# A change to a kernel

A Trainium2 kernel in Tile for eight cores. Each change is traced through the code before it is run; then its result is given, and at the end why.

## The inputs

From the reference program:

~~~python
D_MODEL = 1024
BATCH = 1
SEQ = 128
DEPTH = 2
DEC_BATCH = 1
DEC_SEQ = 1024
PAST_LEN = 256
GRID_W = 64
N_EVEN = (DEPTH + 1) // 2
N_ODD = DEPTH // 2
A_WIDTH = D_MODEL // 2
HEAD_DIM = 64
N_HEADS_A = A_WIDTH // HEAD_DIM
WIN_H_MAX = 8
WIN_W = 16
B_WIDTH = D_MODEL - A_WIDTH
POOL_WINDOWS = (2, 4, 8, 16)
N_POOL = len(POOL_WINDOWS)
POOL_GROUP = B_WIDTH // N_POOL
C_WIDTH = D_MODEL
CONV_K = 31
D_FF = 2816
FFN_CONV_K = 3
N_MOD = 6
Q_BLOCK = 128
EPS = 1e-6
NEG_INF = -1e30
kernel_name = "hybrid_natten_pool_conformer_dit_step"
_drawn_inputs = setup_float32
def setup_float32(seed: int = 0) -> dict:
    key = jax.random.key(0)
    ks = jax.random.split(key, 32)
    f32 = jnp.float32
    def nrm(k, shape, s):
        return jax.random.normal(k, shape, f32) * s
    def gain(k, shape):
        return 1.0 + 0.02 * jax.random.normal(k, shape, f32)
    D = D_MODEL
    return {
        "x_prompt": nrm(ks[0], (BATCH, SEQ, D), 1.0),
        "x_sample": nrm(ks[1], (DEC_BATCH, DEC_SEQ, D), 1.0),
        "cache_k": nrm(ks[2], (DEC_BATCH, N_EVEN, PAST_LEN, N_HEADS_A, HEAD_DIM), 1.0),
        "cache_v": nrm(ks[3], (DEC_BATCH, N_EVEN, PAST_LEN, N_HEADS_A, HEAD_DIM), 1.0),
        "c": nrm(ks[4], (DEC_BATCH, D), 1.0),
        "c_ctx": nrm(ks[5], (D,), 1.0),
        "norm_mix": gain(ks[6], (DEPTH, D)),
        "norm_ffn": gain(ks[7], (DEPTH, D)),
        "w_mod": nrm(ks[8], (DEPTH, D, N_MOD * D), 0.5 * D ** -0.5),
        "b_mod": nrm(ks[9], (DEPTH, N_MOD * D), 0.02),
        "w_in_ab": nrm(ks[10], (N_EVEN, D, 3 * A_WIDTH + B_WIDTH), D ** -0.5),
        "q_gain": gain(ks[11], (N_EVEN, HEAD_DIM)),
        "k_gain": gain(ks[12], (N_EVEN, HEAD_DIM)),
        "rpb": nrm(ks[13], (N_EVEN, N_HEADS_A, 2 * WIN_H_MAX - 1, 2 * WIN_W - 1), 0.1),
        "pool_w": nrm(ks[14], (N_EVEN, N_POOL, POOL_GROUP, POOL_GROUP), POOL_GROUP ** -0.5),
        "pool_scale": gain(ks[15], (N_EVEN, B_WIDTH)),
        "w_out_ab": nrm(ks[16], (N_EVEN, A_WIDTH + B_WIDTH, D), (A_WIDTH + B_WIDTH) ** -0.5),
        "conv_pw1": nrm(ks[17], (N_ODD, D, 2 * C_WIDTH), D ** -0.5),
        "conv_dw": nrm(ks[18], (N_ODD, CONV_K, C_WIDTH), CONV_K ** -0.5),
        "conv_dw_b": nrm(ks[19], (N_ODD, C_WIDTH), 0.02),
        "conv_ln_g": gain(ks[20], (N_ODD, C_WIDTH)),
        "conv_ln_b": nrm(ks[21], (N_ODD, C_WIDTH), 0.02),
        "conv_pw2": nrm(ks[22], (N_ODD, C_WIDTH, D), C_WIDTH ** -0.5),
        "ffn_w_in": nrm(ks[23], (DEPTH, D, 2 * D_FF), D ** -0.5),
        "ffn_conv_w": nrm(ks[24], (DEPTH, FFN_CONV_K, 2 * D_FF), FFN_CONV_K ** -0.5),
        "ffn_conv_b": nrm(ks[25], (DEPTH, 2 * D_FF), 0.02),
        "ffn_w_out": nrm(ks[26], (DEPTH, D_FF, D), D_FF ** -0.5),
    }
def setup_float32(seed=0):
    import zlib
    import numpy as np
    out = dict(_drawn_inputs(seed))
    spreads = {}
    factors = {'cache_k': 16.342,
     'cache_v': 14.204,
     'norm_mix': 2.806,
     'norm_ffn': 6.423,
     'q_gain': 8.0,
     'k_gain': 9.862,
     'rpb': 64.0,
     'pool_scale': 8.0,
     'conv_dw_b': 24.15,
     'conv_ln_g': 200.0,
     'conv_ln_b': 191.179,
     'ffn_conv_b': 7.008}
    for name, (base, spread) in spreads.items():
        noise = np.random.default_rng([zlib.crc32(name.encode()), seed]).standard_normal(out[name].shape)
        drawn = base * np.exp(spread * noise) if base else spread * noise
        out[name] = __import__('jax').numpy.asarray(drawn.astype(out[name].dtype))
    for name, factor in factors.items():
        out[name] = (out[name] * factor).astype(out[name].dtype)
    return out
def setup_inputs():
    return {k: jnp.asarray(v).astype(jnp.bfloat16) for k, v in setup_float32(0).items()}
~~~

## The kernel

This version passes the check below. Parts that the changes do not touch are left out, as marked.

~~~python
import contextlib
import ml_dtypes
import numpy as np
from concourse import bass, mybir
from concourse.expressions import smax, smin
BF = mybir.dt.bfloat16
F32 = mybir.dt.float32
A = mybir.AluOpType
AF = mybir.ActivationFunctionType
ET = mybir.EngineType
G = [list(range(8))]
EPS = 1e-6
NEG = -1e30
W = 148
WI = 146
# ... lines 16 to 31 left out
def band_tables():
    tab = np.zeros((4, 128, 6, 128), np.float32)
    def window(n, w):
        m = np.zeros((n, n), np.float64)
        for t in range(n):
            lo = min(max(t - w // 2, 0), n - 1)
            hi = min(max(t - w // 2 + w - 1, 0), n - 1)
# ... lines 39 to 79 left out
def kernel(tc, ins, outs):
# ... lines 81 to 93 left out
    def dep(inst, name, sync=True):
        cls = mybir.DependencyClass.Sync if sync else mybir.DependencyClass.NoSync
        tc.add_manual_dep(inst, name, mybir.DependencyInfo(cls, mybir.DependencyReason.DATA), reason="order")
    with contextlib.ExitStack() as es:
        P1 = es.enter_context(tc.sbuf_pool(name="persist", bufs=1))
        RING = es.enter_context(tc.sbuf_pool(name="ring", bufs=21))
        WK = es.enter_context(tc.sbuf_pool(name="work", bufs=3))
        psum = {}
        def psum_phase(name, **bufs):
# ... lines 103 to 105 left out
            pool = psum["es"].enter_context(tc.psum_pool(name=name, bufs=8, reuse_waits="tile"))
            psum["pool"] = pool
            psum["bufs"] = bufs
        def mm(shape, dt=F32, tag="mm"):
            return psum["pool"].tile(shape, dt, tag=tag, name=tag, bufs=psum["bufs"][tag])
        def P(shape, dt, name, tag=None):
            return P1.tile(shape, dt, name=name, tag=tag or name)
# ... lines 113 to 117 left out
        gates = []
# ... lines 119 to 133 left out
        def kchunk(src2d, c0, k0=0, nk=8):
            def f(t):
                cols = slice(c0, c0 + 256) if isinstance(c0, int) else bass.ds(c0, 256)
                v = src2d[k0 * 128 : (k0 + nk) * 128, cols].rearrange("(k p) n -> p k n", p=128)
                yield t[:, 0:nk, :], v
            return wload(f)
        def mchunk(l, c0, parts=1):
# ... lines 141 to 146 left out
        def rowset(name, n):
            t = P([n, 128], BF, "row_" + name)
            state = [0]
            def add(eng, key, ap2d):
# ... lines 151 to 163 left out
        one = P([128, 1], F32, "one")
# ... lines 165 to 189 left out
        ident = cb[:, 0:128]
# ... lines 191 to 233 left out
        def warm(n, cols=512):
            p = mm([128, 512], tag="mm" if "mm" in psum["bufs"] else "op")
            for _ in range(n):
                nc.tensor.matmul(p[:, 0:cols], ones128, ones[:, 0:cols], start=True, stop=True)
        warm(8)
        pars = {}
        def transpose_rows(name, t):
            n = t.shape[0]
            p = mm([128, n], BF, tag="mm" if "mm" in psum["bufs"] else "tp")
            nc.tensor.transpose(p[:], t[:], ident[0:n, 0:n])
# ... lines 244 to 246 left out
        def pcol(key, i=0, n=1):
            name, r = rows[key]
            return pars[name][:, r + i : r + i + n]
        sc = P([128, 2], BF, "sc")
        ce = P([128, 2], F32, "ce")
        snd1 = P([128, 8, 2, WI], BF, "snd1", tag="snd1")
# ... lines 253 to 257 left out
        nc.vector.tensor_scalar(out=ce[:], in0=cc_[:], scalar1=-1.0, scalar2=40.0, op0=A.mult, op1=A.min)
        nc.scalar.activation(ce[:], ce[:], AF.Exp)
        nc.scalar.activation(ce[:], ce[:], AF.Ln, bias=one[:])
        nc.scalar.activation(ce[:], ce[:], AF.Exp, scale=-1.0)
# ... lines 262 to 264 left out
        nc.vector.tensor_tensor(out=sc[:], in0=ce[:], in1=cc_[:], op=A.mult)
        def modmm(ps, i0, t, n=16):
# ... lines 267 to 274 left out
        def modsum(dst, every, bias, between=lambda: None):
            n = dst.shape[1]
            nc.vector.tensor_reduce(
                out=dst.rearrange("p j t -> p (j t)"),
                in_=every[:].rearrange("p r j t -> p (j t) r"),
                axis=mybir.AxisListType.X,
                op=A.add,
            )
            between()
            nc.vector.tensor_tensor(out=dst, in0=dst, in1=bias.unsqueeze(2).broadcast_to([128, n, 2]), op=A.add)
        def coll(dst, src, **kw):
            with tc.collective(replica_groups=G, shared_outs=[dst], sems=1) as cc:
                inc = cc.remote_dma_broadcast_einops(dst, src, remote_sem=cc.sems[0], **kw)
                cc.wait_inc(cc.sems[0], inc, acquire=[dst])
        def gather(dst, src, pat):
            coll(dst[:], src[:], repeat=pat)
        def a2a(dst, src):
            coll(dst[:], src[:], rearrange="R p S f -> S p R f")
        mod = [P([128, 48, 2], F32, "mod0"), P([128, 48, 2], F32, "mod1")]
        def winc(part):
            return [kchunk(ins["w_in_ab"][0], part * 512 + c * 256) for c in range(2)]
        psm = mm([128, 16, 2])
# ... lines 297 to 301 left out
        gather(every0, mine0, "R p j t -> S p R j t")
        x0 = P([128, 8, W], F32, "x0", tag="xa")
        xps = [mm([128, 2, W]) for _ in range(4)]
# ... lines 305 to 314 left out
        sqs = [WK.tile([128, 2, W], BF, tag="sq2", name="sq2", bufs=4) for _ in range(4)]
        for squares, copies in (((0, 1), ()), ((), (2, 3)), ((2, 3), ()), ((), (0, 1))):
            for k2 in squares:
                nc.scalar.activation(sqs[k2][:], xps[k2][:], AF.Square, scale=1.0 / 32)
# ... lines 319 to 321 left out
        ssn = mm([128, W])
        for i in range(8):
            nc.tensor.matmul(ssn[:], ones128, sqs[i // 2][:, i % 2, :], start=(i == 0), stop=(i == 7))
        def rsq(dst, src, e=eps):
            n = src.shape[-1]
            t = WK.tile([128, 296], F32, tag="lnv", name="lnv", bufs=2)
            tv = t[:, 0:n]
            nc.scalar.activation(tv, src, AF.Ln, bias=e[:])
            return nc.scalar.activation(dst, tv, AF.Exp, scale=-0.5)
# ... lines 331 to 333 left out
        xr = P([128, 8, W], F32, "xr0", tag="xA")
        def xnorm(k2, eng):
            eng.tensor_tensor(
                out=xr[:, 2 * k2 : 2 * k2 + 2, :],
                in0=x0[:, 2 * k2 : 2 * k2 + 2, :],
                in1=rs0[:].unsqueeze(1).broadcast_to([128, 2, W]),
                op=A.mult,
# ... lines 341 to 347 stand in the diff
        modsum(mod[0][:, 0:16, :], every0, pcol("b_mod0", 0, 16), lambda: xnorm(1, nc.vector))
        xnorm(2, nc.vector)
        def mod_scale(l, chunk, gname, name):
            t = P([128, 8, 2], F32, name)
            g = pcol(gname, 8 * l, 8).unsqueeze(2).broadcast_to([128, 8, 2])
            nc.vector.scalar_tensor_tensor(
                out=t[:], in0=mod[l][:, 8 * chunk : 8 * chunk + 8, :], scalar=1.0, in1=g, op0=A.add, op1=A.mult
# ... lines 355 to 362 left out
        cx = slice(130, 147)
        h0f = P([128, 8, 17], F32, "h0f")
        nc.vector.tensor_tensor(out=h0f[:], in0=xr[:, :, cx], in1=ctx_bc(A0, 0), op=A.mult)
        nc.vector.tensor_tensor(out=h0[:, :, cx], in0=h0f[:], in1=ctx_bc(mod[0], 0), op=A.add)
        hc_w = nc.gpsimd.tensor_tensor(out=hf[:, :, cx], in0=h0f[:], in1=ctx_bc(mod[0], 0), op=A.add)
        for t, src in (
# ... lines 369 to 371 left out
        ):
            dep(nc.gpsimd.dma_start(out=t[:], in_=src).ins, hc_w.ins.name)
        sx = slice(1, 130)
        for k in range(8):
            a_, b_ = A0[:, k, 0:1], mod[0][:, k, 0:1]
            if k % 2:
                nc.scalar.activation(h0[:, k, sx], xr[:, k, sx], AF.Identity, bias=b_, scale=a_)
            else:
                nc.vector.tensor_scalar(out=h0[:, k, sx], in0=xr[:, k, sx], scalar1=a_, scalar2=b_, op0=A.mult, op1=A.add)
        for k in range(8):
            a_, b_ = A0[:, k, 0:1], mod[0][:, k, 0:1]
            if k in (1, 4, 7):
                nc.scalar.activation(hf[:, k, sx], xr[:, k, sx], AF.Identity, bias=b_, scale=a_)
            else:
                e = nc.gpsimd if k in (2, 5) else nc.vector
                e.tensor_scalar(out=hf[:, k, sx], in0=xr[:, k, sx], scalar1=a_, scalar2=b_, op0=A.mult, op1=A.add)
            nc.vector.tensor_tensor(out=h0l[:, k, 1:147], in0=hf[:, k, 1:147], in1=h0[:, k, 1:147], op=A.subtract)
        rcv1 = P([128, 8, 2, WI], BF, "rcv1", tag="rcv1")
        sndv = P([128, 8, WI], BF, "sndv")
        rcvv = P([128, 8, WI], BF, "rcvv")
        rcv2 = P([128, 8, W], BF, "rcv2", tag="rcv2")
        kvall = P([128, 8, 128], BF, "kvall")
        everyb = P([128, 8, 32, 2], F32, "everyb", tag="Bf")
        qg = P([128, 1], F32, "qg")
        kg = P([128, 1], F32, "kg")
        def proj(chunks, hs, mids=None):
            ps = [mm([128, 2, WI]) for _ in range(2)]
# ... lines 399 to 414 left out
        def head_sq(ps):
            sq = WK.tile([128, 2, WI], BF, tag="qsq", name="qsq", bufs=4)
            nc.scalar.activation(sq[:], ps[:], AF.Square)
            return sq
        def head_scale(sq):
            s2 = mm([128, 2 * WI])
            nc.tensor.matmul(s2[:], blk, sq[:].rearrange("p j w -> p (j w)"), start=True, stop=True)
            rr = WK.tile([128, 2, WI], F32, tag="qr", name="qr", bufs=3)
# ... lines 423 to 425 left out
        def slots(t, pair, e, a):
            v = t[:, 4 * pair : 4 * pair + 4].rearrange("p (t e) a w -> p t e a w", e=2)
            return v[:, :, e, a, :]
        def vslots(pair, e):
            return sndv[:, 4 * pair : 4 * pair + 4, :].rearrange("p (t e) w -> p t e w", e=2)[:, :, e, :]
        def k_out(pair, ps, rr):
            for e in range(2):
                o = 64 * e
                w = nc.vector.scalar_tensor_tensor(
                    out=slots(snd1, pair, e, 1)[0:64],
# ... lines 436 to 438 left out
                    op0=A.mult,
                    op1=A.mult,
                )
            return w
        qf = [WK.tile([128, 2, WI], F32, tag="qf", name="qf", bufs=2) for _ in range(2)]
        def q_scale(pair, ps, rr):
            nc.vector.scalar_tensor_tensor(out=qf[pair][:], in0=ps[:], scalar=qg[:], in1=rr[:], op0=A.mult, op1=A.mult)
        def q_hi(pair, copy):
            for e in range(2):
                o = 64 * e
                copy[e](slots(snd1, pair, e, 0)[o : o + 64], qf[pair][o : o + 64])
        def q_lo(pair):
            for e in range(2):
                o, u = 64 * e, 64 - 64 * e
                w = nc.vector.tensor_tensor(
                    out=slots(snd1, pair, e, 0)[u : u + 64],
                    in0=qf[pair][o : o + 64],
                    in1=slots(snd1, pair, e, 0)[o : o + 64],
                    op=A.subtract,
                )
            return w
        def one(w, hs, mids=None):
            ps = mm([128, 2, WI])
# ... lines 462 to 482 left out
        nc.vector.tensor_scalar(out=qg[:], in0=pcol("q_gain"), scalar1=1.0, scalar2=None, op0=A.mult)
        nc.vector.tensor_scalar(out=kg[:], in0=pcol("k_gain"), scalar1=8.0, scalar2=None, op0=A.mult)
        def k_fin():
            krr = [head_scale(q) for q in ksq]
            for pair in range(2):
# ... lines 488 to 494 stand in the diff
        q1 = one(winq[1], (h0, h0l), {5: [lambda: q_fin(0, q0, q0sq)]})
        q1sq = head_sq(q1)
        snd_w = []
        def bias_tables():
            for j0, n in ((0, 8), (8, 7)):
                pm = mm([128, 8, 64])
                nc.tensor.matmul(pm[:, 0:n, :], flip, mraw[:, j0 : j0 + n, :], start=True, stop=False)
                nc.tensor.matmul(
                    pm[:, 0:n, :], ident, vneg_t.unsqueeze(1).broadcast_to([128, n, 64]), start=False, stop=True
                )
                for e in range(2):
                    h0_, h1_ = 64 * e, 64 * e + 64
                    copy = nc.scalar.copy if e else nc.vector.tensor_copy
                    copy(mbig[h0_:h1_, j0 + e : j0 + e + n, :], pm[h0_:h1_, 0:n, :])
            nc.gpsimd.tensor_copy(mint[0:64, 0:8, :], mbig[0:64, 3:11, :])
            nc.gpsimd.tensor_copy(mint[64:128, 1:9, :], mbig[64:128, 4:12, :])
            p = mm([128, 2, 128], BF)
            for t in range(2):
                nc.tensor.transpose(p[:, t, :], kc_raw[:, t].rearrange("p e d -> p (e d)"), ident)
            nc.scalar.copy(kch[:], p[:])
        cB = es.enter_context(contextlib.ExitStack())
        cc = cB.enter_context(
            tc.collective(
                replica_groups=G, shared_outs=[rcv1[:], rcvv[:], everyb[:], kvall[:], rcv2[:]], sems=4
            )
        )
        vps = proj(winv, (h0,), {2: [lambda: snd_w.append(q_fin(1, q1, q1sq))]})
        inc = cc.remote_dma_broadcast_einops(
            rcv1[:].rearrange("p r a f -> p r (a f)"),
            snd1[:].rearrange("p r a f -> p r (a f)"),
            remote_sem=cc.sems[0],
            rearrange="R p S f -> S p R f",
# ... lines 527 to 533 stand in the diff
                copy = nc.scalar.copy if e else nc.vector.tensor_copy
                copy(vslots(pair, e)[64:128], ps[64 * e : 64 * e + 64])
        pps = proj(winp, (h0,))
        pts = []
        for pair, ps in enumerate(pps):
# ... lines 539 to 544 stand in the diff
                nc.tensor.matmul(p2[:, j, :], poolw[:, 2 * pair + j, :], pt[:, j, :], start=True, stop=True)
            for j in range(2):
                t = 2 * pair + j
                for e in range(2):
                    o = 64 * e
                    dst, src, sc_ = vslots(pair, e)[0:64, j, :], p2[o : o + 64, j, :], pcol("pool_scale", t)[o : o + 64]
                    if pair:
# ... lines 552 to 562 stand in the diff
        woutc = []
        def woutchunk(c0):
            def f(t):
                v = ins["w_out_ab"][0, :, c0 : c0 + 256].rearrange("(w k p) n -> w p k n", w=2, p=64)
                yield t[0:64, :, :], v[0]
                yield t[64:128, :, :], v[1]
            return wload(f)
        for c in range(4):
            woutc.append(woutchunk(c * 256))
        for r0, r1 in ((0, 4), (4, 8)):
            nc.vector.tensor_copy(rcv1[64:128, r0:r1, 1, :], rcv1[0:64, r0:r1, 1, :])
        kk = rcv1[:, :, 1, :]
        qc = P([128, 8, 16], BF, "qc")
        kc = P([64, 8, 16], BF, "kc")
        vp = P([128, 8, 16], BF, "vp")
        nc.gpsimd.tensor_copy(qc[:], rcv1[:, :, 0, 130:146])
        nc.gpsimd.tensor_copy(kc[:], rcv1[0:64, :, 1, 130:146])
        nc.gpsimd.tensor_copy(vp[:], rcvv[:, :, 130:146])
        snd2 = P([128, 8, W], BF, "snd2", tag="snd2")
        for c0, c1 in ((0, 1), (129, 131), (147, 148)):
            nc.vector.memset(snd2[:, :, c0:c1], 0.0)
        vt = P([128, 9, 192], BF, "vt", tag="gt")
        nc.gpsimd.memset(vt[:, :, 128:192], 1.0)
        def blk_info(c):
            if c == 8:
                return None, 0, 0, 0, 128
            s0 = min(max(2 * c - 4, 0), 8) // 2
            interior = 2 <= c <= 5
            nk = 576 if interior else 512
            j0 = 0 if interior else 2 * s0 - 2 * c + 7
            return interior, s0, nk, j0, nk + 256
        def scores(c):
            interior, s0, nk, jb, tot = blk_info(c)
            sp = mm([128, 1024], tag="big")
# ... lines 597 to 602 left out
            q = rcv1[:, c, 0, 0:128]
            nc.tensor.matmul(sp[:, 0:512], ident, btab[:, jb : jb + 8, :], start=True, stop=False)
            nc.tensor.matmul(sp[:, 0:512], q, kk[:, s0 : s0 + 4, 0:128], start=False, stop=True)
            if interior:
                nc.tensor.matmul(sp[:, 512:576], ident, btab[:, 8, :], start=True, stop=False)
                nc.tensor.matmul(sp[:, 512:576], q, kk[:, s0 + 4, 0:64], start=False, stop=True)
            nc.tensor.matmul(sp[:, nk:tot], q, kch[:].rearrange("p t n -> p (t n)"), start=True, stop=True)
            return sp
        def rowmax(c, sp):
            nmx = WK.tile([128, 1], F32, tag="nmx", name="nmx")
            nc.vector.tensor_reduce(
                out=nmx[:], in_=sp[:, 0 : blk_info(c)[4]], axis=mybir.AxisListType.X, op=A.max, negate=True
            )
            return nmx
        def expo(c, sp, nmx):
            tot = blk_info(c)[4]
            pe = WK.tile([128, 832], BF, tag="pe", name="pe")
            nc.scalar.activation(pe[:, 0:tot], sp[:, 0:tot], AF.Exp, bias=nmx[:])
            return pe
        def pieces(c):
            interior, s0, nk, jb, tot = blk_info(c)
            if c == 8:
                return [(0, 128, vt[:, 8, 64:192])]
            out = [(i * 128, 128, vt[:, s0 + i, 64:192]) for i in range(4)]
            out += [(nk + 128 * t, 128, vcr[:, t, :]) for t in range(2)]
            if interior:
                out.append((512, 64, vt[0:64, s0 + 4, 64:192]))
            return out
        def transposes(c, pe):
            pc = pieces(c)
            n = len(pc)
            tp = mm([128, 7, 128], BF, "tp")
            for i, (o, m, _) in enumerate(pc):
                nc.tensor.transpose(tp[:, i, :], pe[:, o : o + 128], ident)
            return tp, n
        def spread(a, copy):
            tp, n = a
            pT = WK.tile([128, 7, 128], BF, tag="pT", name="pT", bufs=3)
            copy(pT[:, 0:n, :], tp[:, 0:n, :])
            return pT
        def weighted(c, pT, op):
            pc = pieces(c)
            for i, (o, m, v) in enumerate(pc):
                nc.tensor.matmul(op, v, pT[0:m, i, :], start=(i == 0), stop=(i == len(pc) - 1))
        def finish(op, dst):
            k = op.shape[1]
            ln = WK.tile([128, 2, 128], F32, tag="dln", name="dln", bufs=2)
            nc.scalar.activation(ln[64:128, 0:k], op[64:128], AF.Ln)
            den = WK.tile([64, 2, 128], F32, tag="den", name="den", bufs=2)
            nc.scalar.activation(den[:, 0:k], ln[64:128, 0:k], AF.Exp, scale=-1.0)
            o, r = op[0:64], den[:, 0:k]
            if dst.shape[-1] == 16:
                o = o.rearrange("p k (r c) -> p (k r) c", c=16)
                r = r.rearrange("p k (r c) -> p (k r) c", c=16)
            return nc.vector.tensor_tensor(out=dst, in0=o, in1=r, op=A.mult)
        def pooled(b0, b1, p):
            for b in range(b0, b1):
                if b == 8:
                    terms = [(8, 5)]
                elif b == 0:
                    terms = [(0, 3), (1, 2)]
                elif b == 7:
# ... lines 665 to 667 left out
                for i, (sb, bt) in enumerate(terms):
                    nc.tensor.matmul(
                        p[:, b - b0, :], vt[:, sb, 0:64], band[:, bt, :], start=(i == 0), stop=(i == len(terms) - 1)
                    )
        def values(c0, c1, copy):
            p = mm([128, 4, 128], BF, "tp")
            for b in range(c0, c1):
                src = rcvv[:, b, 0:128] if b < 8 else vp[:].rearrange("p r c -> p (r c)")
                nc.tensor.transpose(p[:, b - c0, :], src, ident)
            copy(vt[:, c0:c1, 0:128], p[:, 0 : c1 - c0, :])
        kvo = P([128, 128], BF, "kvo")
        sp, nm, pe_, pT, op = {}, {}, {}, {}, {}
        warm(2)
# ... lines 681 to 685 left out
        psb = mm([128, 32, 2], tag="op")
        modmm(psb, 0, wmb[0])
        for i in range(9):
# ... lines 689 to 691 left out
            tp = transposes(i, pe_[i])
            if i + 1 < 9:
                pe_[i + 1] = expo(i + 1, sp[i + 1], nm[i + 1])
            pT[i] = spread(tp, nc.scalar.copy if i in (1, 4, 7) else nc.vector.tensor_copy)
            if i == 0:
                values(0, 4, nc.vector.tensor_copy)
            if i == 1:
                values(4, 8, nc.scalar.copy)
            if i == 1:
# ... lines 701 to 719 stand in the diff
            for c in (i - 1,) if i < 8 else (7, 8):
                if c < 0:
                    continue
                if c % 2 == 0:
                    op[c // 2] = mm([128, 2, 128], tag="op")
# ... lines 725 to 727 left out
                if c == 8:
                    finish(op[4][:, 0:1, :], snd2[0:64, :, 131:147])
                elif c % 2:
                    finish(op[c // 2][:], snd2[0:64, c - 1 : c + 1, 1:129])
                if i == 8 and c == 7:
# ... lines 733 to 738 stand in the diff
            w = [
                nc.vector.tensor_copy(t[:, 1:8, 130:131], t[:, 0:7, 146:147]),
                nc.vector.tensor_copy(t[:, 0:7, 147:148], t[:, 1:8, 131:132]),
                nc.vector.tensor_copy(t[:, 0:7, 129:130], t[:, 1:8, 1:2]),
# ... lines 743 to 758 stand in the diff
        transpose_rows("c", rowc)
        fcw = []
        for l in range(2):
            ft = P([128, 176], F32, f"fcw{l}")
            p0 = mm([128, 176], BF)
            nc.tensor.transpose(p0[:, 0:128], fct[l][0][:], ident)
            nc.tensor.transpose(p0[:, 128:176], fct[l][1][:], ident[0:48, 0:48])
            nc.scalar.copy(ft[:], p0[:])
            fcw.append(ft)
        warm(4)
        modsum(mod[0][:, 16:48, :], everyb, pcol("b_mod0", 16, 32))
        A0f = mod_scale(0, 4, "norm_ffn", "A0f")
        class Norm:
            def __init__(self, Asc, l, bchunk, lo, hi, masked, name):
                self.A, self.lo, self.hi, self.n = Asc, lo, hi, hi - lo
                self.l, self.bc, self.masked, self.name = l, bchunk, masked, name
                self.Bf = P([128, 8, W], F32, "Bf_" + name, tag="Bf")
                for ty, s0, s1 in SEGS:
                    s0, s1 = max(s0, lo), min(s1, hi)
                    nc.gpsimd.tensor_copy(
                        self.Bf[:, :, s0:s1],
                        mod[l][:, 8 * bchunk : 8 * bchunk + 8, ty : ty + 1].broadcast_to([128, 8, s1 - s0]),
                    )
                if masked:
                    for i, c in enumerate(EDGES):
                        nc.gpsimd.tensor_scalar(
# ... lines 785 to 788 left out
                            op0=A.mult,
                        )
                self.xA = P([128, 8, W], F32, "xA_" + name, tag="xA")
                self.ss = None
                self.sq = []
            def feed(self, x, k):
                lo, hi, n = self.lo, self.hi, self.n
                if self.ss is None:
                    self.ss = mm([128, W])
                    if self.masked:
                        nc.tensor.matmul(self.ss[:, 0:n], ones[0:1, 0:128], emask[0:1, lo:hi], start=True, stop=False)
                sq = WK.tile([128, W], BF, tag="sqn", name="sqn", bufs=4)
# ... lines 801 to 819 stand in the diff
                    k, sq = self.sq.pop(0)
                    nc.tensor.matmul(
                        self.ss[:, 0 : self.n], ones128, sq[:, 0 : self.n],
                        start=(k == 0 and not self.masked), stop=(k == 7),
                    )
            def finish(self):
                lo, hi, n = self.lo, self.hi, self.n
# ... lines 827 to 830 left out
                for k0, k1 in ((0, 1), (1, 2), (6, 8), (2, 4), (4, 6)):
                    e = nc.gpsimd if k0 == 6 else nc.vector
                    sl = slice(k0, k1)
                    e.tensor_tensor(
                        out=self.xA[:, sl, lo:hi],
                        in0=self.xA[:, sl, lo:hi],
                        in1=rs[:, 0:n].unsqueeze(1).broadcast_to([128, k1 - k0, n]),
                        op=A.mult,
                    )
                    w = e.tensor_tensor(
                        out=h[:, sl, lo:hi], in0=self.xA[:, sl, lo:hi], in1=self.Bf[:, sl, lo:hi], op=A.add
                    )
                    if k0 == 6:
                        self.pool_w = w
                warm(6)
                return h
        def residual(dst, x, ps, m, l, chunk, plo, phi):
            for ty, s0, s1 in SEGS:
                s0, s1 = max(s0, plo), min(s1, phi)
                w = nc.vector.scalar_tensor_tensor(
                    out=dst[:, m, s0:s1],
                    in0=ps[:, s0 - plo : s1 - plo],
                    scalar=mod[l][:, 8 * chunk + m, ty : ty + 1],
                    in1=x[:, m, s0:s1],
                    op0=A.mult,
                    op1=A.add,
                )
            return w
        def group_mm(tiles, h, lo, hi, outer):
            ps = [mm([128, hi - lo]) for _ in tiles]
# ... lines 861 to 863 left out
            for k, i in order:
                w, c = tiles[i]
                nc.tensor.matmul(ps[i][:], w[:, k, c : c + 128], h[:, k, lo:hi], start=(k == 0), stop=(k == 7))
            return ps
        n_f0 = Norm(A0f, 0, 3, 0, W, True, "f0")
        x1 = P([128, 8, W], F32, "x1", tag="xb")
        for m in range(8):
            (ps,) = group_mm([(woutc[m // 2], (m % 2) * 128)], rcv2, 0, W, False)
            x1_w = residual(x1, x0, ps, m, 0, 2, 0, W)
            n_f0.feed(x1, m)
            n_f0.stat(2)
        def ffn(l, h, name, after, pre=()):
            pre = list(pre)
            fw = fcw[l]
            table(SILU, after)
            gt = P([128, 22, WI], BF, "gt_" + name, tag="gt")
            def gate_tile(mt, pa, pg):
# ... lines 881 to 887 stand in the diff
                    nc.vector.scalar_tensor_tensor(
                        out=t[:], in0=ps[:, 0:146], scalar=fw[:, ch : ch + 1], in1=t[:], op0=A.mult, op1=A.add
                    )
                    nc.vector.scalar_tensor_tensor(
# ... lines 892 to 898 stand in the diff
                return i
            for j in range(11):
                wa = pre.pop(0) if pre else kchunk(ins["ffn_w_in"][l], j * 256)
                wg = pre.pop(0) if pre else kchunk(ins["ffn_w_in"][l], 2816 + j * 256)
                if j == 0:
# ... lines 904 to 911 left out
            for mc in range(4):
                ws = [kchunk(ins["ffn_w_out"][l], mc * 256, kb, min(8, 22 - kb)) for kb in (0, 8, 16)]
                for sub in range(2):
                    ps = mm([128, WI])
# ... lines 916 to 918 left out
                            ws[k // 8][:, k % 8, sub * 128 : sub * 128 + 128],
                            gt[:, k, :],
                            start=(k == 0),
                            stop=(k == 21),
                        )
# ... lines 924 to 935 stand in the diff
        )
        cc.wait_inc(cc.sems[0], inc, acquire=[every1[:]])
        modsum(mod[1][:], every1, pcol("b_mod1", 0, 48))
        A1m = mod_scale(1, 1, "norm_mix", "A1m")
        A1f = mod_scale(1, 4, "norm_ffn", "A1f")
        n_m1 = Norm(A1m, 1, 0, 1, 147, False, "m1")
        wp = P([128, 4, 8], F32, "wp")
        wp_w = nc.gpsimd.memset(wp[:], 0.0)
        dep(wp_w.ins, n_f0.pool_w.ins.name)
# ... lines 945 to 953 stand in the diff
            out=dg[:],
            in0=i4.unsqueeze(1).broadcast_to([128, 32, 32]),
# ... lines 956 to 965 stand in the diff
            n_m1.feed(x2, m)
            n_m1.stat(1)
            if m == 2:
                for i in range(2):
                    w = nc.sync.dma_start(out=outs[2 + i][0, 0], in_=kvall[:, :, 64 * i : 64 * i + 64])
                    dep(w.ins, x2_w.ins.name)
        for i, c in enumerate((1, 128, 131, 146)):
            nc.vector.tensor_copy(snd3[:, :, 146 + i : 147 + i], x2[:, :, c : c + 1])
        wa1, wg1 = [], []
        for c in range(4):
            wa1.append(kchunk(ins["conv_pw1"][0], c * 256))
            wg1.append(kchunk(ins["conv_pw1"][0], 1024 + c * 256))
        h1 = n_m1.finish()
        table(SILU, n_m1.last)
        def glu(m, pa, pg):
            th = WK.tile([128, WI], F32, tag="th", name="th", bufs=2)
            t = nc.scalar.activation(th[:], pg[:], AF.Tanh, scale=0.5)
            return t, nc.vector.scalar_tensor_tensor(
                out=snd3[:, m, 0:146], in0=th[:], scalar=1.0, in1=pa[:], op0=A.add, op1=A.mult
            )
        ps = group_mm([(wa1[0], 0), (wg1[0], 0), (wa1[0], 128), (wg1[0], 128)], h1, 1, 147, True)
        glu(0, ps[0], ps[1])
        glu(1, ps[2], ps[3])
        for m in range(2, 8):
            o = (m % 2) * 128
            ps = group_mm([(wa1[m // 2], o), (wg1[m // 2], o)], h1, 1, 147, False)
            t_w, g_w = glu(m, ps[0], ps[1])
        table(LNEXP, t_w)
# ... lines 994 to 1019 stand in the diff
                (CB, 128, snd4[:, :, 131:147]),
            )[part]
            ps = mm([128, n])
            for i in range(8):
                for g in range(4):
                    nc.tensor.matmul(
                        ps[32 * g : 32 * g + 32, :],
                        dg[:, 8 * g + i, :],
                        Bg[:, g, t0 + 4 * i : t0 + 4 * i + n],
                        start=(i == 0),
# ... lines 1030 to 1043 stand in the diff
        halos(snd4)
        inc = cc.remote_dma_broadcast_einops(rcv4[:], snd4[:], remote_sem=cc.sems[2], rearrange="R p S f -> S p R f")
        cc.wait_inc(cc.sems[2], inc, acquire=[rcv4[:]])
        cC.close()
        warm(12)
        n_f1 = Norm(A1f, 1, 3, 0, W, True, "f1")
        for i, c in enumerate(EDGES):
            nc.gpsimd.tensor_copy(x2[:, :, c : c + 1], rcv4[:, :, 148 + i : 149 + i])
        mu = mm([128, W])
        for k in range(8):
            nc.tensor.matmul(mu[:], ones128, rcv4[:, k, 0:148], start=(k == 0), stop=(k == 7))
        mus = P([128, W], F32, "mus")
        nc.scalar.activation(mus[:], mu[:], AF.Copy, scale=1.0 / 1024)
        cen = P([128, 8, W], F32, "cen", tag="Bg")
        var = mm([128, W])
        for k2 in range(4):
            kk2 = slice(2 * k2, 2 * k2 + 2)
            e = nc.gpsimd if k2 == 3 else nc.vector
            e.tensor_tensor(
                out=cen[:, kk2, :],
                in0=rcv4[:, kk2, 0:148],
                in1=mus[:].unsqueeze(1).broadcast_to([128, 2, W]),
                op=A.subtract,
            )
            sq = WK.tile([128, 2, W], BF, tag="sq2", name="sq2", bufs=4)
            nc.scalar.activation(sq[:], cen[:, kk2, :], AF.Square, scale=1.0 / 32)
            for j in range(2):
                nc.tensor.matmul(var[:], ones128, sq[:, j, :], start=(k2 + j == 0), stop=(k2 + j == 4))
        warm(8)
# ... lines 1073 to 1076 left out
        for k2 in range(4):
            kk2 = slice(2 * k2, 2 * k2 + 2)
            nc.vector.tensor_tensor(
# ... lines 1080 to 1082 left out
                op=A.mult,
            )
            for k in (2 * k2, 2 * k2 + 1):
                last = nc.scalar.activation(
                    hc[:, k, :], cen[:, k, :], AF.Silu, bias=pcol("ln_b", k), scale=pcol("ln_g", k)
# ... lines 1088 to 1097 left out
        xo = P([128, 8, W], BF, "xo", tag="rcv2")
        xoc = P([128, 8, 16], BF, "xoc")
        chunks = {1: (0, 2), 3: (2, 4), 5: (4, 6), 6: (6, 7), 7: (7, 8)}
        alls, allc = {}, {}
        fours = P([32, 4, 8, 128], BF, "allc", tag="Bg")
        last_c = P([16, 8, 128], BF, "allc7", tag="snd2")
        for i, (m, tag) in enumerate(((1, "snd1"), (3, "rcv1"), (5, "xA"), (6, "Bf"), (7, "hl"))):
# ... lines 1105 to 1107 left out
        cc = es.enter_context(
            tc.collective(
                replica_groups=G, shared_outs=[t[:] for t in alls.values()] + [fours[:], last_c[:]], sems=5
            )
        )
        def emit(m):
            c0 = max(a for a, b in chunks.values() if a <= m)
            if m == c0:
                emit.s = WK.tile([128, 256], BF, tag="fin_s", name="fin_s", bufs=3)
            o = (m - c0) * 128
            p = mm([128, 128], BF)
            nc.tensor.transpose(p[:], xo[:, m, 1:129], ident)
            nc.scalar.copy(emit.s[:, o : o + 128], p[:])
            if m not in chunks:
                return
            n = m + 1 - c0
            p = mm([128, 128], BF)
            nc.tensor.transpose(p[0 : 16 * n, :], xoc[:, c0 : m + 1, :].rearrange("p m c -> p (m c)"), ident)
            fin_c = WK.tile([32, 128], BF, tag="fin_c", name="fin_c", bufs=3)
            nc.scalar.copy(fin_c[0 : 16 * n, :], p[0 : 16 * n, :])
            sem = cc.sems[list(chunks).index(m)]
            inc = cc.remote_dma_broadcast_einops(
                alls[m][:], emit.s[:, 0 : n * 128], remote_sem=sem, repeat="R p f -> S p R f"
            )
            inc += cc.remote_dma_broadcast_einops(
                allc[m], fin_c[0 : 16 * n, :], remote_sem=sem, repeat="R p f -> S p R f"
            )
            cc.wait_inc(sem, inc, acquire=[alls[m][:], allc[m]])
            f0, f1 = c0 * 128, (m + 1) * 128
            nc.sync.dma_start(out=outs[1][0, :, f0:f1].rearrange("(r p) f -> p r f", p=128), in_=alls[m][:])
            for i in range(n):
                nc.sync.dma_start(
                    out=outs[0][0, :, f0 + i * 128 : f0 + i * 128 + 128].rearrange("(r c) f -> c r f", c=16),
                    in_=allc[m][16 * i : 16 * i + 16],
# ... lines 1142 to 1148 stand in the diff
        psum["es"].close()
~~~

## The check

Each version is built for the chip and then run in the instruction-level simulator with its race detector on. The run must end, and the outputs must be finite and agree with the reference within bounds. A version can fail by a data race, a semaphore race, a deadlock, NaN or inf, wrong values, a read of memory that it has not written, or a refusal by the build. The simulator fills memory that was never written with NaN and refuses most reads of bytes that still belong to an earlier tile. Tile gives a tile its slot at its first write; tiles of one tag take their slots in the order in which the code first writes them, while other ready work may be reordered; a deadlock over slots is found when the kernel is built. The race detector takes semaphore waits and drains, with what follows from them, as order. Queue order serves between TensorE's matmuls and transposes, except in the row-tile case below; on another engine it does not order a compute instruction's write after an earlier compute instruction's read, whatever the distance. It also counts as data races, when nothing orders them, two engines on one PSUM bank and 32-partition quadrant, reads included; two matmuls from different row tiles of one tiling mode into one bank and quadrant; and two Pool instructions in which different Q7 cores both read or both write the same 16 partitions, the cores being counted from each operand's start partition. A wait on an engine's compute instruction covers its earlier compute instructions. Most reads of SBUF or PSUM bytes last written under another tensor's name are refused, padding included.

## Change 1, to the kernel above

~~~diff
--- before.py
+++ after.py
@@ -341,7 +341,7 @@
             )
         xnorm(3, nc.gpsimd)
         xnorm(0, nc.vector)
-        warm(6)
+        warm(9)
         band = P([128, 6, 128], BF, "band", tag="dg")
         edge = P([128, 4], F32, "edge")
         emask = P([1, W], BF, "emask")
@@ -488,7 +488,7 @@
                 k_out(pair, kps[pair], krr[pair])
         def q_fin(pair, ps, sq):
             q_scale(pair, ps, head_scale(sq))
-            q_hi(pair, (nc.gpsimd.tensor_copy, nc.scalar.copy))
+            q_hi(pair, (nc.gpsimd.tensor_copy, nc.scalar.copy if pair else nc.gpsimd.tensor_copy))
             return q_lo(pair)
         q0 = one(winq[0], (h0, h0l), {5: [k_fin]})
         q0sq = head_sq(q0)
@@ -527,7 +527,7 @@
         )
         cc.wait_inc(cc.sems[0], inc, acquire=[rcv1[:]])
         wmb = [mchunk(0, 2048)]
-        gates.append(snd_w[-1].ins.name)
+        gates.append(cc.last_trigger.ins.name)
         wmb.append(mchunk(0, 4096))
         for pair, ps in enumerate(vps):
             for e in range(2):
@@ -539,6 +539,7 @@
             pt = WK.tile([128, 2, WI], BF, tag="pt", name="pt", bufs=2)
             (nc.scalar.copy if pair else nc.vector.tensor_copy)(pt[:], ps[:])
             pts.append(pt)
+        bias_tables()
         for pair, pt in enumerate(pts):
             p2 = mm([128, 2, WI])
             for j in range(2):
@@ -552,11 +553,10 @@
                         nc.scalar.activation(dst, src, AF.Identity, scale=sc_)
                     else:
                         v_w = nc.vector.tensor_scalar(out=dst, in0=src, scalar1=sc_, scalar2=None, op0=A.mult)
-        bias_tables()
-        gates.append(v_w.ins.name)
         inc = cc.remote_dma_broadcast_einops(
             rcvv[:], sndv[:], remote_sem=cc.sems[1], rearrange="R p S f -> S p R f"
         )
+        gates.append(cc.last_trigger.ins.name)
         cc.wait_inc(cc.sems[1], inc, acquire=[rcvv[:]])
         wm1 = [mchunk(1, 2048 * j) for j in range(3)]
         psum_phase("psB", tp=2, op=2, big=2)
@@ -701,19 +701,6 @@
                 modmm(psb, 16, wmb[1])
                 mineb = P([128, 32, 2], F32, "mineb")
                 nc.vector.tensor_copy(mineb[:], psb[:])
-            if i == 2:
-                values(8, 9, nc.vector.tensor_copy)
-                p = mm([128, 64], BF, "tp")
-                nc.tensor.transpose(p[:], kc[:].rearrange("p r c -> p (r c)"), ident[0:64, 0:64])
-                nc.scalar.copy(kvo[:, 0:64], p[:])
-                nc.gpsimd.tensor_copy(kvo[:, 64:128], vt[:, 8, 64:128])
-                inc = cc.remote_dma_broadcast_einops(
-                    everyb[:], mineb[:], remote_sem=cc.sems[2], repeat="R p j t -> S p R j t"
-                )
-                inc += cc.remote_dma_broadcast_einops(
-                    kvall[:], kvo[:], remote_sem=cc.sems[2], repeat="R p f -> S p R f"
-                )
-                cc.wait_inc(cc.sems[2], inc, acquire=[everyb[:], kvall[:]])
             if i == 7:
                 pp = [mm([64, 4, 128], tag="big")]
                 pooled(0, 4, pp[0])
@@ -733,6 +720,19 @@
                     pp.append(mm([64, 5, 128], tag="big"))
                     pooled(4, 9, pp[1])
                     nc.scalar.copy(snd2[64:128, :, 131:147], pp[1][:, 4, :].rearrange("p (r c) -> p r c", c=16))
+            if i == 5:
+                values(8, 9, nc.scalar.copy)
+                p = mm([128, 64], BF, "tp")
+                nc.tensor.transpose(p[:], kc[:].rearrange("p r c -> p (r c)"), ident[0:64, 0:64])
+                nc.scalar.copy(kvo[:, 0:64], p[:])
+                nc.gpsimd.tensor_copy(kvo[:, 64:128], vt[:, 8, 64:128])
+                inc = cc.remote_dma_broadcast_einops(
+                    everyb[:], mineb[:], remote_sem=cc.sems[2], repeat="R p j t -> S p R j t"
+                )
+                inc += cc.remote_dma_broadcast_einops(
+                    kvall[:], kvo[:], remote_sem=cc.sems[2], repeat="R p f -> S p R f"
+                )
+                cc.wait_inc(cc.sems[2], inc, acquire=[everyb[:], kvall[:]])
         nc.vector.tensor_copy(snd2[64:128, 4:8, 1:129], pp[1][:, 0:4, :])
         ordered.close()
         def halos(t):
@@ -743,16 +743,18 @@
                 nc.vector.tensor_copy(t[:, 1:8, 0:1], t[:, 0:7, 128:129]),
             ]
             gates.extend(i.ins.name for i in w)
-        pre0 = [kchunk(ins["ffn_w_in"][0], c + 256 * j) for j in range(5) for c in (0, 2816)]
+        pre0 = [kchunk(ins["ffn_w_in"][0], c + 256 * j) for j in range(4) for c in (0, 2816)]
         assert not smalls
         halos(snd2)
         inc = cc.remote_dma_broadcast_einops(rcv2[:], snd2[:], remote_sem=cc.sems[3], rearrange="R p S f -> S p R f")
         cc.wait_inc(cc.sems[3], inc, acquire=[rcv2[:]])
         cB.close()
+        gates.clear()
         gates.append(cc.last_trigger.ins.name)
         psum_phase("psC", mm=8)
         psb1 = mm([128, 48, 2])
         for j in range(3):
+            warm(2)
             modmm(psb1, 16 * j, wm1[j])
         mineb1 = P([128, 48, 2], F32, "mineb1")
         nc.scalar.copy(mineb1[:], psb1[:])
@@ -801,19 +803,11 @@
                 nc.scalar.activation(sq[:, 0:n], x[:, k, lo:hi], AF.Square, scale=1.0 / 32)
                 for ty, s0, s1 in SEGS:
                     s0, s1 = max(s0, lo), min(s1, hi)
-                    if ty == 0 and k % 2:
-                        nc.scalar.activation(
-                            self.xA[:, k, s0:s1], x[:, k, s0:s1], AF.Identity, scale=self.A[:, k, ty : ty + 1]
-                        )
-                        continue
-                    e = nc.gpsimd if ty == 0 else nc.vector
-                    e.tensor_scalar(
-                        out=self.xA[:, k, s0:s1],
-                        in0=x[:, k, s0:s1],
-                        scalar1=self.A[:, k, ty : ty + 1],
-                        scalar2=None,
-                        op0=A.mult,
-                    )
+                    dst, src, a = self.xA[:, k, s0:s1], x[:, k, s0:s1], self.A[:, k, ty : ty + 1]
+                    if ty == (k + 1) % 2:
+                        nc.scalar.activation(dst, src, AF.Identity, scale=a)
+                    else:
+                        nc.gpsimd.tensor_scalar(out=dst, in0=src, scalar1=a, scalar2=None, op0=A.mult)
                 self.sq.append((k, sq))
             def stat(self, keep):
                 while len(self.sq) > keep:
@@ -881,7 +875,7 @@
                 cv = []
                 for half, ps in ((0, pa), (1, pg)):
                     ch = half * 22 + mt
-                    t = WK.tile([128, WI], BF, tag=f"cv{half}", name="cv")
+                    t = WK.tile([128, WI], BF, tag=f"cv{half}", name="cv", bufs=6)
                     nc.scalar.activation(
                         t[:], ps[:, 1:147], AF.Identity, bias=fw[:, 132 + ch : 133 + ch], scale=fw[:, 44 + ch : 45 + ch]
                     )
@@ -892,7 +886,7 @@
                         out=t[:], in0=ps[:, 2:148], scalar=fw[:, 88 + ch : 89 + ch], in1=t[:], op0=A.mult, op1=A.add
                     )
                     cv.append(t)
-                sl = WK.tile([128, WI], BF, tag="sl", name="sl")
+                sl = WK.tile([128, WI], BF, tag="sl", name="sl", bufs=5)
                 i = nc.scalar.activation(sl[:], cv[0][:], AF.Silu)
                 e = nc.vector if mt == 21 else nc.gpsimd
                 e.tensor_tensor(out=gt[:, mt, :], in0=sl[:], in1=cv[1][:], op=A.mult)
@@ -924,12 +918,16 @@
                     yield 2 * mc + sub, ps
         h = n_f0.finish()
         snd3 = P([128, 8, 150], BF, "snd3", tag="snd1")
-        rcv3 = P([128, 8, 150], BF, "rcv3", tag="rcv1")
+        rcv3 = P([128, 8, 22], BF, "rcv3", tag="rcv1")
         rcv4 = P([128, 8, 152], BF, "rcv4", tag="rcv2")
         every1 = P([128, 8, 48, 2], F32, "every1", tag="xs_in")
+        SB, CB = 1, 1057
+        Bg = P([128, 4, 1218], BF, "Bg")
+        for c0, c1 in ((0, 16), (1037, CB + 15), (CB + 140, 1218)):
+            dep(nc.gpsimd.memset(Bg[:, :, c0:c1], 0.0).ins, n_f0.pool_w.ins.name, sync=False)
         cC = es.enter_context(contextlib.ExitStack())
         cc = cC.enter_context(
-            tc.collective(replica_groups=G, shared_outs=[every1[:], rcv3[:], rcv4[:]], sems=3)
+            tc.collective(replica_groups=G, shared_outs=[every1[:], rcv3[:], rcv4[:], Bg[:]], sems=3)
         )
         inc = cc.remote_dma_broadcast_einops(
             every1[:], mineb1[:], remote_sem=cc.sems[0], repeat="R p j t -> S p R j t"
@@ -945,9 +943,10 @@
         for g in range(4):
             for s in range(4):
                 n = 8 if s < 3 else 7
+                q = (g + s) % 4
                 src = pcol("dw", 0, 31)[32 * g : 32 * g + 32, s : s + 4 * n - 3 : 4]
                 nc.gpsimd.tensor_scalar(
-                    out=wp[32 * s : 32 * s + 32, g, 0:n], in0=src, scalar1=0.5, scalar2=None, op0=A.mult
+                    out=wp[32 * q : 32 * q + 32, g, 0:n], in0=src, scalar1=0.5, scalar2=None, op0=A.mult
                 )
         dg = P([128, 32, 32], BF, "dg")
         nc.gpsimd.tensor_tensor(
@@ -956,10 +955,6 @@
             in1=wp[:].rearrange("p g i -> p (g i)").unsqueeze(2).broadcast_to([128, 32, 32]),
             op=A.mult,
         )
-        SB, CB = 0, 1056
-        Bg = P([128, 4, 1216], BF, "Bg")
-        for c0, c1 in ((0, 15), (1036, CB + 15), (CB + 140, 1216)):
-            dep(nc.gpsimd.memset(Bg[:, :, c0:c1], 0.0).ins, wp_w.ins.name, sync=False)
         x2 = P([128, 8, W], F32, "x2", tag="xa")
         for m, ps in ffn(0, h, "f0", n_f0.last, pre0):
             x2_w = residual(x2, x1, ps, m, 0, 5, 1, 147)
@@ -994,26 +989,37 @@
         wp2 = [kchunk(ins["conv_pw2"][0], c * 256) for c in range(2)]
         gates.append(g_w.ins.name)
         wp2 += [kchunk(ins["conv_pw2"][0], 512 + c * 256) for c in range(2)]
-        inc = cc.remote_dma_broadcast_einops(rcv3[:], snd3[:], remote_sem=cc.sems[1], rearrange="R p S f -> S p R f")
-        cc.wait_inc(cc.sems[1], inc, acquire=[rcv3[:]])
+        own = [Bg[32 * g : 32 * g + 32, g, SB + 15 : SB + 15 + 1024] for g in range(4)]
+        inc = 0
+        for g in range(4):
+            inc += cc.remote_dma_broadcast_einops(
+                own[g].rearrange("p (r f) -> p r f", r=8),
+                snd3[32 * g : 32 * g + 32, :, 0:128],
+                remote_sem=cc.sems[1],
+                rearrange="R p S f -> S p R f",
+            )
+        inc += cc.remote_dma_broadcast_einops(
+            rcv3[:], snd3[:, :, 128:150], remote_sem=cc.sems[1], rearrange="R p S f -> S p R f"
+        )
+        cc.wait_inc(cc.sems[1], inc, acquire=own + [rcv3[:]])
         warm(9)
         snd4 = P([128, 8, 152], BF, "snd4", tag="snd2")
         for c0, c1 in ((0, 1), (129, 131), (147, 152)):
             nc.vector.memset(snd4[:, :, c0:c1], 0.0)
         engs = (nc.vector.tensor_copy, nc.scalar.copy, nc.vector.tensor_copy, nc.gpsimd.tensor_copy)
         for part in range(3):
+            lo, hi = ((0, 544), (544, 1040), (0, 0))[part]
             for g in range(4):
+                gp = slice(32 * g, 32 * g + 32)
                 for s in range(4):
-                    gp, sp_ = slice(32 * g, 32 * g + 32), slice(32 * s, 32 * s + 32)
+                    q = (g + s) % 4
+                    qp = slice(32 * q, 32 * q + 32)
                     if part == 2:
-                        dst = Bg[sp_, g, CB + 15 - s : CB + 143 - s].rearrange("p (r t) -> p r t", t=16)
-                        src = rcv3[gp, :, 130:146]
-                    else:
-                        r0, r1 = ((0, 5), (5, 8))[part]
-                        o = SB + 15 - s
-                        dst = Bg[sp_, g, o + 128 * r0 : o + 128 * r1].rearrange("p (r t) -> p r t", t=128)
-                        src = rcv3[gp, r0:r1, 0:128]
-                    engs[s](dst, src)
+                        dst = Bg[qp, g, CB + 15 - s : CB + 143 - s].rearrange("p (r t) -> p r t", t=16)
+                        engs[s](dst, rcv3[gp, :, 2:18])
+                    elif s:
+                        a, b = max(lo, 15 - s), min(hi, 1039 - s)
+                        engs[(s + 3 * (g % 2)) % 4](Bg[qp, g, SB + a : SB + b], Bg[gp, g, SB + a + s : SB + b + s])
             t0, n, dst = (
                 (SB, 512, snd4[:, 0:4, 1:129]),
                 (SB + 512, 512, snd4[:, 4:8, 1:129]),
@@ -1030,14 +1036,12 @@
                         stop=(i == 7),
                         tile_position=(0, 32 * g),
                     )
-            nc.vector.tensor_scalar(
-                out=dst,
-                in0=ps[:].rearrange("p (r t) -> p r t", r=dst.shape[1]),
-                scalar1=pcol("dw_b", 0),
-                scalar2=None,
-                op0=A.add,
-            )
-        for i, (c, d) in enumerate(((147, 1), (146, -1), (149, 1), (148, -1))):
+            src = ps[:].rearrange("p (r t) -> p r t", r=dst.shape[1])
+            if part == 1:
+                nc.scalar.activation(dst, src, AF.Identity, bias=pcol("dw_b", 0))
+            else:
+                nc.vector.tensor_scalar(out=dst, in0=src, scalar1=pcol("dw_b", 0), scalar2=None, op0=A.add)
+        for i, (c, d) in enumerate(((19, 1), (18, -1), (21, 1), (20, -1))):
             dst = snd4[:, 1:8, 148 + i : 149 + i] if d == 1 else snd4[:, 0:7, 148 + i : 149 + i]
             src = rcv3[:, 0:7, c : c + 1] if d == 1 else rcv3[:, 1:8, c : c + 1]
             nc.gpsimd.tensor_copy(dst, src)
@@ -1142,7 +1146,7 @@
                 )
         for m, ps in ffn(1, h, "f1", n_f1.last):
             residual(xo, x3, ps, m, 1, 5, 1, 147)
-            nc.gpsimd.tensor_copy(xoc[:, m, :], xo[:, m, 131:147])
+            nc.vector.tensor_copy(xoc[:, m, :], xo[:, m, 131:147])
             if m:
                 emit(m - 1)
         emit(7)
~~~

### Trace

1. Hunks in order.
 - `warm(6)` becomes `warm(9)`: one "mm" tile, more matmuls.
 - `q_hi`: for pair 0 both copies go to Pool, `qf` to `snd1`.
 - Gate for `mchunk(0, 4096)`: `snd_w[-1]` becomes `cc.last_trigger`.
 - `bias_tables()` moves before the `p2` loop; "mm" tiles, `mbig`, `mint`, `kch`.
 - Gate for `wm1`: `v_w` becomes the trigger of the `rcvv` send.
 - `values(8, 9)`, `kvo` and the sends on `sems[2]` move from i=2 to the end of trip i=5; "tp" tiles.
 - `pre0` shrinks from ten loads to eight; `gates.clear()`; `warm(2)` before each `modmm(psb1, ...)`.
 - `feed`: `xA` scaling is split between ScalarE and Pool.
 - `cv` bufs 3 to 6, `sl` bufs 3 to 5.
 - `Bg` [128,4,1218] is created earlier with SB=1, CB=1057, and becomes a shared output; `rcv3` shrinks to 22 columns.
 - `wp` quadrants rotate by q=(g+s)%4.
 - Four sends go straight into `Bg`, a fifth into `rcv3`; the shifted copies of parts 0 and 1 come from `Bg`; part 1 bias goes to ScalarE; halo columns are 18 to 21.
 - `xoc` copy moves to VectorE.

2. `q_hi`. Pair 0, e=0 copies `qf[0][0:64]`; e=1 copies `qf[0][64:128]` into `snd1[64:128]`. Both operands are SBUF, legal for Pool. Do different Q7 cores write the same 16 partitions? The halves are 0-63 and 64-127 and are disjoint. `q_lo` then reads `slots(...)[o : o + 64]` and `qf` at the same start on VectorE, ordered by the tile access. Closed.

3. Gates. `cc.last_trigger` is taken after `inc = cc.remote_dma_broadcast_einops(...)` each time, so it names an existing trigger. Can a gated load feed its own gate? The first gate is the `rcv1` send, which needs `snd1`. The load gated on it is `wmb[1]`, used in `modmm(psb, 16, wmb[1])` at i=1. The second gate needs `sndv`, made from `winv`, `winp` and `poolw`; `wm1` is used only for `psb1` after cB. No cycle. `snd_w` and `v_w` have no printed reader left. `gates.clear()` is followed at once by an append, and the trigger comes after the halo copies it drops.

4. `bias_tables()` earlier. The `pt` copies precede it in code, so the `pps` banks can be released. Its tiles `pm`, `pm`, `p` are each read by copies inside the function, and `p2` follows. No tile waits for a later one. `mbig`, `mint` and `kch` are still written before `scores`.

5. The block at i=5. Psum phase psB has tp=2, op=2 and big=2 (4096 bytes each): 2+2+4 = 8 banks. Who reads `vt[:, 8]` before i=5? `weighted(8)` runs at i=8; `pooled(0, 4)` at i=7 serves blocks 0 to 3, while block 8 with its term (8, 5) belongs to `pooled(4, 9)` at i=8, c=7. The only earlier reader was the `kvo` copy, which moved along. `mineb` is written at i=1 and stays in its own slot. At i=5 the tp tiles are: `transposes(5)` read by `spread`, then the values tile read by `nc.scalar.copy`, then the [128,64] tile read by `nc.scalar.copy`. Each has its reader before a third is needed. Both sends add to one `inc`, and the single wait on `sems[2]` asks for the sum. It is still before `cB.close()`, and `everyb` is read after. Closed.

6. `pre0` of eight. `ffn` pops two per trip while `pre` lasts: j=0 to 3 from `pre0`, and j=4 uses `kchunk`, whose columns continue at 4*256. Ring use falls. `assert not smalls` follows with two fewer `wload` calls; whether those calls drain `smalls` is in the left-out lines, so nothing is concluded. `warm(2)` writes its own "mm" tile, hence another bank; with 8 buffers `psb1` keeps its bank and accumulation bits.

7. `feed`. k=0: ty 1 on ScalarE, ty 0 on Pool. k=1: ty 0 on ScalarE, ty 1 on Pool. k=7 as k=1. Each segment is written exactly once. Sources are `x1`, `x2` and their like in SBUF, not PSUM, so Pool may read them. The scale pointer is fp32 [128,1]. Closed.

8. Space. `cv` adds 2*3 slots of 292 bytes, about 320 padded; `sl` adds two: about 2.5 KiB. `Bg` goes from 9728 to 9744 bytes per partition. `rcv3` sits under "rcv1", whose maximum is 8*2*146*2 = 4672. The total cannot be formed.

9. `Bg` geometry. Own data is columns SB+15 = 16 to 1040. The memsets cover 0-16, 1037-1072 and 1197-1218. Shift s writes from `SB + max(0, 15-s)`: 15, 14, 13, all at or below 16, so no hole. Part 0 ends at SB+544 = 545; part 1 starts there and ends at 1+1039-s = 1039, 1038, 1037. For s=3 the memset at 1037 joins exactly. Sources end at SB+1039 = 1040, the end of own.
 Part 0 matmuls read from 1 to 1+28+512 = 541, below 545. Part 1 reads from 513 to 513+28+512 = 1053, below 1072. Part 2 writes 1072-s to 1200-s and reads 1057 to 1057+28+128 = 1213, below 1218. For s=3 data stops at 1197, the memset start. No unwritten byte is read.

10. Values. Output t, tap 4i+s reads shifted column 1+t+4i, which holds own column 1+t+4i+s = 16+(t-15+4i+s). That is the input t-15+tap, as wanted. Quadrant q=(g+s)%4 holds shift s in `Bg`, and `wp[32 * q ..., g]` holds the same taps. s=0 gives q=g, the quadrant the send fills. For g=1, s=3: q=0 in both. Every quadrant is covered once per g. The wp slot i=7 for s=3 stays zero by the memset.

11. Could a peer's write meet the local memset at columns 1037-1039 of own? The memsets stand before `tc.collective(... Bg[:])`, which declares those bytes shared, so they are earlier accesses of a declared output. The `sync=False` edge is additional ordering behind `n_f0.pool_w` on Pool and removes no tracked dependency. How the context signals readiness is not printed, so it is not counted as a fault. After the send, `cc.wait_inc(cc.sems[1], inc, acquire=own + [rcv3[:]])` waits for all five increments summed. The Trainium skill says only the full DMA count means that data landed; the sum is exactly that. Sliced acquires of a shared tensor also occur in `emit`, with `allc[m]`.

12. Engines of the shifts. g=0: s=1 ScalarE, s=2 VectorE, s=3 Pool. g=1: VectorE, ScalarE, VectorE. Each reads `Bg[gp]` and writes another quadrant, so input and output never overlap. Pool writes quadrant 3 for g=0 and quadrant 1 for g=2, over memset columns 13-15, which full-width Pool memsets wrote with other cores. Is that ordered? These copies read bytes acquired by the wait, the memsets precede the shared declaration, and Tile tracks the overwrite. Starts are at multiples of 32; odd bf16 offsets meet the skill's SBUF rule that an operand start at a multiple of its element size. All operands are SBUF.

13. `rcv3` columns: old 130-146 less 128 gives 2-18; 146, 147, 148, 149 give 18, 19, 20, 21, matching `((19, 1), (18, -1), (21, 1), (20, -1))`. The part 1 activation reads PSUM and writes bf16 to SBUF with a per-partition bias: legal. The four `tile_position=(0, 32 * g)` tiles are column tiles in different quadrants, and K=128 remains. `xoc` on VectorE follows the VectorE residual, tracked by Tile.

14. Weighing. No printed line yields a fault. The riskiest new access is the set of remote writes into `Bg` beside local memsets and shifts; the wait with `acquire=own + [rcv3[:]]` and the memsets' place before the collective close it. What remains open is the left-out load helper and the space total. The forecast is a pass.

Verdict before the run: it passes the check (chance of passing: 79 in 100).

### Result

The version passed the check.

## Why change 1 passed

A near version failed with a data race:

~~~text
concourse.bass_interp.WorkerRaceCondition: Worker process crashed during simulation: 3 (exit code 1), 5 (exit code 1), 6 (exit code 1), 7 (exit code 1)
Worker 3 raised bass_rust.RaceCondition: Multi-core race on Bg_1269: prior op issued by core 2, current op issued by core 0 (detected on core 2)
WRITE(Bg_1269) without proper synchronization with prior op WRITE(Bg_1269) which is core 2 Pool instruction #58, but this WRITE is only synchronized with core 2 Pool instructions through #56.
The two writes touch different bytes of one aligned 4-byte SBUF block, which the hardware read-modify-writes as a unit.
[cut]
~~~

From that version to this one:

~~~diff
--- before.py
+++ after.py
@@ -922,6 +922,8 @@
         rcv4 = P([128, 8, 152], BF, "rcv4", tag="rcv2")
         every1 = P([128, 8, 48, 2], F32, "every1", tag="xs_in")
-        SB, CB = 0, 1056
-        Bg = P([128, 4, 1216], BF, "Bg")
+        SB, CB = 1, 1057
+        Bg = P([128, 4, 1218], BF, "Bg")
+        for c0, c1 in ((0, 16), (1037, CB + 15), (CB + 140, 1218)):
+            dep(nc.gpsimd.memset(Bg[:, :, c0:c1], 0.0).ins, n_f0.pool_w.ins.name, sync=False)
         cC = es.enter_context(contextlib.ExitStack())
         cc = cC.enter_context(
@@ -954,6 +956,4 @@
             op=A.mult,
         )
-        for c0, c1 in ((0, 15), (1036, CB + 15), (CB + 140, 1216)):
-            dep(nc.gpsimd.memset(Bg[:, :, c0:c1], 0.0).ins, wp_w.ins.name, sync=False)
         x2 = P([128, 8, W], F32, "x2", tag="xa")
         for m, ps in ffn(0, h, "f0", n_f0.last, pre0):
~~~

The risky place is the direct push of eight cores' data into `Bg`, whose margins this core zeroes itself. The memsets' place keeps it right.

The memsets stand before `tc.collective(... Bg[:])`, so they are earlier accesses of a declared output. With `SB, CB = 1, 1057`, own data starts at column 16, byte 32. Sender r writes from byte 32 + 256r, and a g row is 2436 bytes, so every segment starts and ends on a 4-byte boundary.

The near version had `SB, CB = 0, 1056` and memset `Bg` after the collective opened. Own data began at column 15, byte 30. The memset of columns 0 to 14 and core 0's push from column 15 thus shared the block of bytes 28 to 31. The message says just that: a Pool write on core 2, a write issued by core 0, "different bytes of one aligned 4-byte SBUF block", with synchronization only through #56 and not #58. The pair is likely the (0, 15) memset and core 0's push, whose segment is the lowest.

The rule comes from the message. By the same arithmetic, neighbouring senders there shared blocks too: columns 142 and 143 belong to cores 0 and 1.

On a chip. No chip run of this version is shown, and a pass in the simulator leaves that open.

The trace in hindsight. The forecast was right. Steps 11 and 14 decided it, by the memsets' place before the collective, which is the cause. Step 11 tested only the byte overlap at columns 1037 to 1039. The trace never tested 4-byte blocks: not the low edge at columns 15 and 16, nor the edges between senders, which `SB = 1` puts at byte 32 + 256r. Step 11 left open how the context signals readiness; the pass settles that the check accepts this order. Step 8 left the space total open and step 6 the unseen load helper; the pass settles both for this version.

To carry over. When several cores push straight into one SBUF tensor that is also written locally, check that local fills of the margins stand before the collective that declares the tensor, also where a fill and a push share only an aligned 4-byte block.
